# A change to a kernel

A Trainium2 kernel in Tile. Each change is traced through the code before it is run; then its result is given, and at the end why.

## The inputs

From the reference program:

~~~python
D_MODEL = 1024
BATCH = 1
SEQ = 1024
DEPTH = 2
N_META = 16
D_RNN = D_MODEL
LRU_HEADS = 16
LRU_HEAD_DIM = D_RNN // LRU_HEADS
CONV_A = 4
LRU_C = 8.0
D_CONV = D_MODEL
CONV_B = 3
N_GROUPS = 4
EXPERTS_PER_GROUP = 8
N_EXPERTS = N_GROUPS * EXPERTS_PER_GROUP
TOP_K = 2
D_EXPERT = D_MODEL // 2
BLK = 128
N_MIXERS = 2
N_A_LAYERS = (DEPTH + 1) // 2
N_B_LAYERS = DEPTH // 2
ALPHA = (2.0 * DEPTH) ** 0.25
BETA = (8.0 * DEPTH) ** -0.25
LN_EPS = 1e-5
kernel_name = "hybrid_rglru_shortconv_hmoe_deepnorm"
_drawn_inputs = setup_inputs
def setup_inputs(seed: int = 0) -> dict:
    key = jax.random.key(seed)
    ks = jax.random.split(key, 24)
    def nrm(k, shape, scale):
        return jax.random.normal(k, shape, jnp.float32) * scale
    u = jax.random.uniform(ks[10], (N_A_LAYERS, D_RNN), jnp.float32, 0.9, 0.999)
    a0 = u ** (1.0 / LRU_C)
    lru_lambda = jnp.log(a0) - jnp.log1p(-a0)
    return {
        "x": nrm(ks[0], (BATCH, SEQ, D_MODEL), 1.0),
        "meta_tokens": nrm(ks[1], (N_META, D_MODEL), 1.0),
        "lru_w_in": nrm(ks[2], (N_A_LAYERS, D_MODEL, 2 * D_RNN), D_MODEL ** -0.5),
        "lru_conv_w": nrm(ks[3], (N_A_LAYERS, CONV_A, D_RNN), CONV_A ** -0.5),
        "lru_conv_b": nrm(ks[4], (N_A_LAYERS, D_RNN), 0.01),
        "lru_w_a": nrm(ks[5], (N_A_LAYERS, LRU_HEADS, LRU_HEAD_DIM, LRU_HEAD_DIM), LRU_HEAD_DIM ** -0.5),
        "lru_b_a": nrm(ks[6], (N_A_LAYERS, D_RNN), 0.01),
        "lru_w_i": nrm(ks[7], (N_A_LAYERS, LRU_HEADS, LRU_HEAD_DIM, LRU_HEAD_DIM), LRU_HEAD_DIM ** -0.5),
        "lru_b_i": nrm(ks[8], (N_A_LAYERS, D_RNN), 0.01),
        "lru_lambda": lru_lambda,
        "lru_w_out": nrm(ks[9], (N_A_LAYERS, D_RNN, D_MODEL), BETA * D_RNN ** -0.5),
        "sc_w_in": nrm(ks[11], (N_B_LAYERS, D_MODEL, 3 * D_CONV), D_MODEL ** -0.5),
        "sc_conv_w": nrm(ks[12], (N_B_LAYERS, CONV_B, D_CONV), CONV_B ** -0.5),
        "sc_w_out": nrm(ks[13], (N_B_LAYERS, D_CONV, D_MODEL), BETA * D_CONV ** -0.5),
        "moe_w_group": nrm(ks[14], (DEPTH, D_MODEL, N_GROUPS), D_MODEL ** -0.5),
        "moe_b_group": nrm(ks[15], (DEPTH, N_GROUPS), 0.01),
        "moe_w_expert": nrm(ks[16], (DEPTH, D_MODEL, N_EXPERTS), D_MODEL ** -0.5),
        "moe_b_expert": nrm(ks[17], (DEPTH, N_GROUPS, EXPERTS_PER_GROUP), 0.01),
        "moe_w_gate": nrm(ks[18], (DEPTH, N_EXPERTS, D_MODEL, D_EXPERT), D_MODEL ** -0.5),
        "moe_w_up": nrm(ks[19], (DEPTH, N_EXPERTS, D_MODEL, D_EXPERT), D_MODEL ** -0.5),
        "moe_w_down": nrm(ks[20], (DEPTH, N_EXPERTS, D_EXPERT, D_MODEL), BETA * D_EXPERT ** -0.5),
        "ln_g": 1.0 + nrm(ks[21], (DEPTH, 2, D_MODEL), 0.02),
        "ln_b": nrm(ks[22], (DEPTH, 2, D_MODEL), 0.02),
    }
def setup_inputs(seed=0):
    import zlib
    import numpy as np
    out = dict(_drawn_inputs(seed))
    spreads = {}
    factors = {'meta_tokens': 2.791,
     'lru_conv_b': 3.072,
     'lru_b_a': 49.766,
     'lru_b_i': 52.925,
     'moe_b_group': 29.095,
     'moe_b_expert': 8.0}
    for name, (base, spread) in spreads.items():
        noise = np.random.default_rng([zlib.crc32(name.encode()), seed]).standard_normal(out[name].shape)
        drawn = base * np.exp(spread * noise) if base else spread * noise
        out[name] = __import__('jax').numpy.asarray(drawn.astype(out[name].dtype))
    for name, factor in factors.items():
        out[name] = (out[name] * factor).astype(out[name].dtype)
    return out
~~~

## The kernel

This version passes the check below. Parts that the changes do not touch are left out, as marked.

~~~python
import math
from contextlib import ExitStack
import concourse.bass as bass
import concourse.tile as tile
from concourse import mybir
from concourse.bass import ds
from concourse.masks import make_identity
from concourse._compat import with_exitstack
F32 = mybir.dt.float32
F32R = mybir.dt.float32r
BF = mybir.dt.bfloat16
I32 = mybir.dt.int32
AF = mybir.ActivationFunctionType
OP = mybir.AluOpType
AX = mybir.AxisListType
D = 1024
S = 1024
NM = 16
T = S + NM
KD = D // 128
NG = 4
NE = 32
F = 512
KF = F // 128
SLOT = 128
ALPHA = math.sqrt(2.0)
EPS = 1e-5
PAGE = 1040
NPAGES = 45
BIG = 1 << 20
META = 8
BLOCKS = [[[META, 0, 1], [2], [3], [4], [5], [6], [7]], [[0, 1, 2], [3], [4], [5], [6], [7]]]
ROUTES = [[[META, 0, 1], [2, 3, 4], [5, 6], [7]], [[0, 1, 2], [3, 4], [5, 6], [7]]]
# ... lines 34 to 36 left out
def hybrid(ctx, tc, x, meta_tokens, lru_w_in, lru_conv_w, lru_conv_b, lru_w_a, lru_b_a, lru_w_i, lru_b_i,
# ... lines 38 to 41 left out
    NLV = -(-(S + 2) // SLOT) if cap == SLOT else -(-(S + 2 - cap) // SLOT) + 1
    NCOL = NLV * NE
    NOV = (2 * (S + 2)) // SLOT if cap == SLOT else 64
    cst = ctx.enter_context(tc.tile_pool(name="cst", bufs=1))
    pgs = ctx.enter_context(tc.tile_pool(name="pgs", bufs=1))
    sml = ctx.enter_context(tc.tile_pool(name="sml", bufs=2))
    psp = ctx.enter_context(tc.tile_pool(name="psp", bufs=1, space=bass.MemoryType.PSUM))
    drm = ctx.enter_context(tc.tile_pool(name="drm", bufs=1, space=bass.MemoryType.DRAM))
    ctx.enter_context(tc.manual_schedule())
    V, A, P, PE, SP = nc.vector, nc.scalar, nc.gpsimd, nc.tensor, nc.sync
    A_LIVE, B_LIVE, OUT_LIVE = NPAGES - 15, NPAGES - 9, NPAGES - 10
    live = [0]
    spacer = cst.tile([1, 1], F32, name="spacer")
    def page(dt=F32, name="pg"):
        live[0] += 1
        assert live[0] <= NPAGES, f"{live[0]} pages at {name}"
        return pgs.tile([128, PAGE], dt, name=name, tag="pg", bufs=NPAGES)
    def free(*ts):
        live[0] -= len(ts)
    def bank(name="bk"):
        return psp.tile([128, 512], F32, name=name, tag="bk", bufs=8)
    def f(ap):
        return ap.bitcast(F32)
    def split(src, hi, lo, eng=V):
        A.activation(hi, src, AF.Copy)
        eng.tensor_tensor(lo, src, f(hi), op=OP.subtract)
    def dump(name, ap):
        if name in dbg:
            SP.dma_start(dbg[name], ap)
    items = []
    def item(src, shape):
        items.append(dict(src=src, shape=shape))
        return len(items) - 1
    def wcol(w, c0, n):
        return w[:, c0:c0 + n].rearrange("(k p) n -> p k n", p=128)
    def wrow(w, r0, nk):
        return w[r0:r0 + 128 * nk, :].rearrange("(k p) n -> p k n", p=128)
# ... lines 79 to 84 left out
    def moe_items(l):
        for e in range(NE + 1):
            if e < NE:
                gate_it[l, e] = [item(wrow(moe_w_gate[l, e], 256 * j, 2), (2, F)) for j in range(4)]
            if e > 0:
                down_it[l, e - 1] = [item(wrow(moe_w_down[l, e - 1], 128 * j, 1), (1, D)) for j in range(4)]
            if e < NE:
                up_it[l, e] = [item(wrow(moe_w_up[l, e], 256 * j, 2), (2, F)) for j in range(4)]
# ... lines 93 to 99 left out
    def load_next():
        it = items[n_loaded[0]]
        k, n = it["shape"]
        it["raw"] = page(name="wraw")
        it["v"] = lambda t: t[:, :k * n].rearrange("p (k n) -> p k n", k=k)
        SP.dma_start(it["v"](it["raw"]), it["src"])
        n_loaded[0] += 1
    def split_next(eng):
        if n_loaded[0] == n_split[0]:
            load_next()
        it = items[n_split[0]]
        it["hi"], it["lo"] = page(F32R, "whi"), page(F32R, "wlo")
        w = it["shape"][0] * it["shape"][1]
        split(it["raw"][:, :w], it["hi"][:, :w], it["lo"][:, :w], eng)
        free(it["raw"])
        it["h"], it["l"] = it["v"](it["hi"]), it["v"](it["lo"])
        n_split[0] += 1
    limit = [wo_it[-1] + 1]
    def pump(maxlive):
        while live[0] < maxlive and n_loaded[0] < limit[0]:
            load_next()
    def need(i, ahead=1, eng=V):
        while n_split[0] <= min(i + ahead, limit[0] - 1):
            split_next(eng)
        return items[i]
    def drop(i):
        free(items[i]["hi"], items[i]["lo"])
    ident = cst.tile([128, 128], F32, name="ident")
    make_identity(nc, ident)
    xt = {}
    def load_x(j):
        xt[j] = page(name="xt")
        if j == 8:
            SP.dma_start(xt[j][:NM, :D], meta_tokens)
        else:
            SP.dma_start(xt[j][:, :D], x[0, 128 * j:128 * j + 128, :])
    for j in (8, 0, 1):
# ... lines 137 to 157 left out
    par = cst.tile([128, 136], F32, name="par")
    hb2 = cst.tile([128, 2, KD], F32, name="hb2")
    ecst = cst.tile([128, KD], F32, name="ecst")
    V.memset(ecst, math.e)
    mhalf = cst.tile([128, 1], F32, name="mhalf")
# ... lines 163 to 165 left out
    h2d = drm.tile([S, D], F32, name="h2d")
    iota32, iota32b, vmask, thr = (cst.tile([128, n], F32, name=nm) for nm, n in
                                   (("iota32", NE), ("iota32b", NE), ("vmask", 1), ("thr", 16)))
    tri, ones = (cst.tile([128, 128], BF, name=nm) for nm in ("tri", "ones"))
    xg = [cst.tile([128, D], F32, name=f"xg{i}") for i in range(2)]
    wsum = [cst.tile([128, NG + NE], F32, name=f"ws{l}") for l in range(2)]
    jpg = []
    def small_constants():
        for nm, w in (("a", lru_w_a), ("i", lru_w_i)):
# ... lines 175 to 177 left out
            for s in range(2):
                P.dma_start(tv[64 * s:64 * s + 64, :, 64 * s:64 * s + 64],
                            w[0].rearrange("(c s) d e -> s d c e", s=2)[s])
            gw_raw.append(t)
        P.iota(iota32, pattern=[[1, NE]], base=0, channel_multiplier=0, allow_small_or_imprecise_dtypes=True)
        jpg.append(page(name="jp"))
        jp = jpg[0][:, :128]
        P.iota(jp, pattern=[[1, 128]], base=0, channel_multiplier=-1, allow_small_or_imprecise_dtypes=True)
        V.memset(ones, 1.0)
        P.iota(thr, pattern=[[SLOT, 16]], base=cap, channel_multiplier=0, allow_small_or_imprecise_dtypes=True)
        for l in range(2):
            rows = S + (2 if l == 0 else 0)
            r = cst.tile([128, 9, 2, 4], F32, name=f"rec{l}")
            V.memset(r, 0.0)
            ri = r.bitcast(I32)
            for w, st in ((0, 0), (1, rows)):
# ... lines 194 to 196 left out
                P.iota(ri[:, o:o + 8, :, w], pattern=[[128, 8], [st, 2]], base=0, channel_multiplier=1)
            recs.append(r)
            w = cst.tile([128, KD, NG + NE], F32, name=f"wr{l}")
            P.dma_start(w[:, :, :NG], moe_w_group[l].rearrange("(k p) n -> p k n", p=128))
            P.dma_start(w[:, :, NG:], moe_w_expert[l].rearrange("(k p) n -> p k n", p=128))
            wr.append(w)
            b = cst.tile([128, NG + NE], F32, name=f"rb{l}")
            bg, be = moe_b_group[l], moe_b_expert[l]
            P.dma_start(b[:, :NG], bass.AP(tensor=bg.tensor, offset=bg.offset, ap=[[0, 128], [1, NG]]))
            P.dma_start(b[:, NG:], bass.AP(tensor=be.tensor, offset=be.offset, ap=[[0, 128], [1, NE]]))
            rbias.append(b)
            tabs.append(drm.tile([SLOT * NCOL, 4], F32, name=f"tab{l}"))
            hdr.append(drm.tile([rows, D], F32, name=f"hd{l}"))
            ysd.append(drm.tile([2 * rows, D], F32, name=f"ys{l}"))
# ... lines 211 to 220 left out
    def late_constants():
        jp = jpg[0]
        V.tensor_scalar(iota32b, iota32, 64.0, None, op0=OP.add)
        V.tensor_scalar(tri, jp[:, :128], 0.0, None, op0=OP.is_gt)
        V.tensor_scalar(vmask, jp[:, 0:1], -2.0, None, op0=OP.is_gt)
        free(jp)
    lnp = {}
    def load_ln(l, n):
        for key, w in (("g", ln_g), ("b", ln_b)):
            t = page(name="ln" + key)
            src = w[l, n]
            SP.dma_start(t[:, :D], bass.AP(tensor=src.tensor, offset=src.offset, ap=[[0, 128], [1, D]]))
            lnp[key] = t
    def ln_stats(s, dst, n=128):
        st = sml.tile([128, 2, 6], F32, name="bnst", bufs=3)
        for i in range(2):
            V.bn_stats(st[:n, i], s[:n, 512 * i:512 * i + 512])
        mv = sml.tile([128, 2], F32, name="bnmv", bufs=4)
        V.bn_aggr(mv[:n], st[:n])
        ve = sml.tile([128, 1], F32, name="ve", bufs=4)
        V.tensor_scalar(ve[:n], mv[:n, 1:2], EPS, None, op0=OP.add)
        rs = sml.tile([128, 1], F32, name="rs", bufs=6)
        P.tensor_tensor(rs[:n], ve[:n], mhalf[:n], op=OP.pow)
        dst["mv"], dst["rs"] = mv, rs
    def ln_shift(d, n=128):
        nb = sml.tile([128, 1], F32, name="nb", bufs=6)
        V.scalar_tensor_tensor(nb[:n], d["mv"][:n, 0:1], -1.0, d["rs"][:n], op0=OP.mult, op1=OP.mult)
        d["nb"] = nb
    def ln_normal(s, d, n=128):
        ln_shift(d, n)
        A.activation(s[:n, :D], s[:n, :D], AF.Identity, bias=d["nb"][:n], scale=d["rs"][:n])
    def ln_affine(s, h, e0, e1):
        e0.tensor_tensor(s[:, :D], s[:, :D], lnp["g"][:, :D], op=OP.mult)
        e1.tensor_tensor(h[:, :D], s[:, :D], lnp["b"][:, :D], op=OP.add)
    def skew(n, stages):
        return [(lambda st=st, i=t - st: stages[st](i)) for t in range(n + len(stages) - 1)
                for st in reversed(range(len(stages))) if 0 <= t - st < n]
    macc = {}
    def transposes(src):
        bks = []
        for a in range(2):
            bk = bank("tr")
            for i in range(4):
                k = 4 * a + i
                PE.transpose(bk[:, 128 * i:128 * i + 128], src[:, 128 * k:128 * k + 128], ident)
            bks.append(bk)
        return bks
    def sm(shape, name, dt=F32, bufs=1):
        return sml.tile([128] + shape, dt, name=name, bufs=bufs)
    def route_logits(l, m, i, hT, st):
        if i == 0:
            st["lg"] = bank("lg")
        v = hT[:, :D].rearrange("p (k n) -> p k n", k=KD)
        n = NG + NE
        for k in range(KD):
            PE.matmul(st["lg"][:, n * i:n * i + n], v[:, k], wr[l][:, k, :], start=k == 0, stop=k == KD - 1)
    def route_pick(l, m, pos, tiles, nrm, st):
        n = NG + NE
        L, sh = sm([m, n], "L"), sm([m, n], "Lsh")
        for i, j in enumerate(tiles):
            V.scalar_tensor_tensor(sh[:, i], wsum[l], nrm[j]["nb"], rbias[l], op0=OP.mult, op1=OP.add)
        for i, j in enumerate(tiles):
            V.scalar_tensor_tensor(L[:, i], st["lg"][:, n * i:n * i + n], nrm[j]["rs"], sh[:, i],
                                   op0=OP.mult, op1=OP.add)
        g4 = L[:, :, :NG]
        def bc(ap, w):
            return ap[:, :, None].to_broadcast([128, m, w])
        def row(ap, w):
            return ap[:, None, :w].to_broadcast([128, m, w])
# ... lines 290 to 295 left out
        def gate_steps():
            V.tensor_scalar(rg, tg, -1.0, 1.0, op0=OP.mult, op1=OP.add)
            yield
            V.reciprocal(rg, rg)
            yield
            V.scalar_tensor_tensor(tg, tg, 1.0, rg, op0=OP.add, op1=OP.mult)
            yield
            V.tensor_reduce(sg, tg, axis=AX.X, op=OP.add)
            yield
            V.reciprocal(sg, sg)
            yield
# ... lines 307 to 316 left out
        for i in range(2):
# ... lines 318 to 320 left out
            if i == 0:
                next(gates, None)
            else:
                V.tensor_tensor(dv[:, 0], vals[:, 0], vals[:, 1], op=OP.subtract)
                A.activation(dv[:, 1], dv[:, 0], AF.Tanh, scale=-0.5)
# ... lines 326 to 333 left out
        M = sm([m, NE], "M", BF, bufs=2)
        V.tensor_tensor(M, oh[:, 0], oh[:, 1], op=OP.add)
        if META in tiles:
            i = tiles.index(META)
            V.tensor_scalar(M[:, i], M[:, i], vmask, None, op0=OP.mult)
        st["M"] = M
# ... lines 340 to 343 left out
    scat = []
    def route_send(l, m, pos, tiles, st):
        oh, ix, M = st["oh"], st["ix"], st["M"]
        rk = bank("rk")
        prev = macc.get(l)
        for i in range(m):
            o = rk[:, NE * i:NE * i + NE]
            PE.matmul(o, tri, M[:, i], start=True, stop=prev is None and i == 0)
            for q in range(i):
                PE.matmul(o, ones, M[:, q], start=False, stop=prev is None and q == i - 1)
            if prev is not None:
                PE.matmul(o, ones, prev, start=False, stop=True)
        acc = sm([NE], "macc", BF, bufs=2)
        parts = [M[:, i] for i in range(m)] + ([prev] if prev is not None else [])
        V.tensor_tensor(acc, parts[0], parts[1], op=OP.add)
        for p in parts[2:]:
# ... lines 360 to 376 left out
        V.scalar_tensor_tensor(di, lv, float(NE - SLOT * NCOL), r2, op0=OP.mult, op1=OP.add)
        for t, j in enumerate(tiles):
            n = 2 if j == META else 128
            for i in range(2):
                P.memset(spacer, 0.0)
                dm = P.indirect_dma_start(out=tabs[l], out_offset=bass.IndirectOffsetOnAxis(ap=di[:n, i, t:t + 1], axis=0),
                                          in_=recs[l][:n, pos + t, i, :], in_offset=None)
                for o in scat:
                    tc.declare_no_dep(dm.ins, o.ins, reason="rows of other slots")
                scat.append(dm)
    def overflow_list(l):
        ps = bank("cnt")
        PE.matmul(ps[:, :NE], ones, macc[l], start=True, stop=True)
        cnt = cst.tile([1, NE], F32, name="cnt", tag="cnt", bufs=1)
        V.tensor_copy(cnt, ps[0:1, :NE])
# ... lines 392 to 395 left out
        nb = cst.tile([1, 3, NE], F32, name="nbx", tag="nbx", bufs=1)
        V.tensor_reduce(nb[:, 0], lev, axis=AX.X, op=OP.add)
        one = cst.tile([1, NE], F32, name="one1", tag="one1", bufs=1)
# ... lines 399 to 401 left out
        el = cst.tile([1, 2, NOV], F32, name="el", tag="el", bufs=1)
# ... lines 403 to 417 left out
        li = cst.tile([1, 2, NOV], I32, name=f"li{l}")
        V.tensor_copy(li, el)
        nn = cst.tile([1, 1], I32, name=f"nn{l}")
        V.tensor_copy(nn, nb[:, 1, NE - 1:NE])
        return li, nn
    def overflow(l, li, nn, rows):
        n = nc.values_load(nn[0:1, 0:1], min_val=0, max_val=NOV)
        with tc.For_i(0, n, 1) as i:
# ... lines 426 to 432 left out
            P.indirect_dma_start(out=og[:, :D], out_offset=None, in_=hdr[l],
                                 in_offset=bass.IndirectOffsetOnAxis(ap=tbi[:, 0:1], axis=0),
                                 bounds_check=rows - 1, oob_is_err=False)
            xT, hp, y = page(name="oxT"), page(name="ohp"), page(name="oy")
            ow = [page(name="ow") for _ in range(2)]
            nw = [0]
            def wload(src, k):
                wp = ow[nw[0] % 2][:, :D].rearrange("p (k n) -> p k n", k=k)
                nw[0] += 1
                SP.dma_start(wp, src)
                return wp
# ... lines 444 to 447 left out
            gu = []
            for w in (moe_w_gate, moe_w_up):
                bk = bank("ogu")
                for j in range(4):
                    wv = wload(w[l, ds(e, 1), 256 * j:256 * j + 256, :].rearrange("o (k p) n -> p (o k) n", p=128), 2)
                    for k in range(2):
                        PE.matmul(bk, xv[:, 2 * j + k], wv[:, k], start=j + k == 0, stop=j == 3 and k == 1)
                gu.append(bk)
            hb, hT = hp[:, :F], hp[:, F:2 * F]
            A.activation(hb, gu[0], AF.Silu)
            V.tensor_tensor(hb, hb, gu[1], op=OP.mult)
            bk = bank("otr")
            for q in range(KF):
                PE.transpose(bk[:, 128 * q:128 * q + 128], hb[:, 128 * q:128 * q + 128], ident)
            V.tensor_copy(hT, bk)
            for q in range(KF):
                wv = wload(moe_w_down[l, ds(e, 1), 128 * q:128 * q + 128, :].rearrange("o p n -> p o n"), 1)
                for a in range(2):
                    PE.matmul(tb2[a], hT[:, 128 * q:128 * q + 128], wv[:, 0, 512 * a:512 * a + 512],
                              start=q == 0, stop=q == KF - 1)
            for a in range(2):
                V.tensor_scalar(y[:, 512 * a:512 * a + 512], tb2[a], tb[:, 2:3], None, op0=OP.mult)
            P.indirect_dma_start(out=ysd[l], out_offset=bass.IndirectOffsetOnAxis(ap=tbi[:, 1:2], axis=0),
                                 in_=y[:, :D], in_offset=None, bounds_check=2 * rows - 1, oob_is_err=False)
            free(xT, hp, y, og, *ow)
    def moe(l, rows, ahead):
        tab = cst.tile([128, NE, 4], F32, name=f"tabs{l}")
        tv = tab.bitcast(I32)
        SP.dma_start(tab.rearrange("p e w -> p (e w)"),
                     tabs[l].rearrange("(s c) w -> s (c w)", s=SLOT)[:, :NE * 4])
        X = {}
        def gather(e):
            P.indirect_dma_start(out=xg[e % 2], out_offset=None, in_=hdr[l],
                                 in_offset=bass.IndirectOffsetOnAxis(ap=tv[:, e, 0:1], axis=0),
                                 bounds_check=rows - 1, oob_is_err=False)
        def xpose(e):
            xh, xl = page(F32R, "xh"), page(F32R, "xl")
            for a, bk in enumerate(transposes(xg[e % 2])):
                split(bk, xh[:, 512 * a:512 * a + 512], xl[:, 512 * a:512 * a + 512])
            X[e] = (xh, xl)
        def proj(e, its, bk, part=range(4)):
            xh, xl = X[e]
            for j in part:
                it = need(its[j], LEAD)
                for k in range(2):
                    kk = 2 * j + k
                    sl = slice(128 * kk, 128 * kk + 128)
                    PE.matmul(bk, xh[:, sl], it["h"][:, k], start=kk == 0, stop=False)
                    PE.matmul(bk, xl[:, sl], it["h"][:, k], start=False, stop=False)
                    PE.matmul(bk, xh[:, sl], it["l"][:, k], start=False, stop=kk == KD - 1)
                drop(its[j])
                pump(MOE_LIVE)
        LEAD, MOE_LIVE = 3, NPAGES - 10
        HB = {}
        def act(e, gb, ub):
            hb = sm([F], "hb")
            A.activation(hb, gb, AF.Silu)
            V.tensor_tensor(hb, hb, ub, op=OP.mult)
            HB[e] = hb
        def hpose(e):
            bk = bank("htr")
            hb = HB.pop(e)
            for q in range(KF):
                PE.transpose(bk[:, 128 * q:128 * q + 128], hb[:, 128 * q:128 * q + 128], ident)
            hp = page(F32R, "hp")
            split(bk, hp[:, :F], hp[:, F:2 * F])
            HB[e] = hp
        ysc = []
        def down(e):
            hp = HB.pop(e)
            hh, hl = hp[:, :F], hp[:, F:2 * F]
            yb = [bank("yb") for _ in range(2)]
            for q in range(KF):
                it = need(down_it[l, e][q], LEAD)
                sl = slice(128 * q, 128 * q + 128)
                for st, w in ((hh, "h"), (hl, "h"), (hh, "l")):
                    for a in range(2):
                        PE.matmul(yb[a], st[:, sl], it[w][:, 0, 512 * a:512 * a + 512],
                                  start=q == 0 and st is hh and w == "h", stop=q == KF - 1 and w == "l")
                drop(down_it[l, e][q])
                pump(MOE_LIVE)
            free(hp)
            y = page(name="y")
            for a in range(2):
                A.activation(y[:, 512 * a:512 * a + 512], yb[a], AF.Copy, scale=tab[:, e, 2:3])
            P.memset(spacer, 0.0)
            st = P.indirect_dma_start(out=ysd[l], out_offset=bass.IndirectOffsetOnAxis(ap=tv[:, e, 1:2], axis=0),
                                      in_=y[:, :D], in_offset=None, bounds_check=2 * rows - 1, oob_is_err=False)
            free(y)
            for o in ysc:
                tc.declare_no_dep(st.ins, o.ins, reason="rows of other slots")
            ysc.append(st)
        gather(0)
        gather(1)
        overflow(l, *overflow_list(l), rows)
        xpose(0)
        gather(2)
        pump(MOE_LIVE)
        for e in range(NE + 1):
            if e < NE:
                gb = bank("gb")
                proj(e, gate_it[l, e], gb, range(3))
            if e > 0:
                hpose(e - 1)
            if e < NE:
                proj(e, gate_it[l, e], gb, range(3, 4))
            if e > 0:
                down(e - 1)
            if e < NE:
                if e + 1 < NE:
                    xpose(e + 1)
                    if e + 3 < NE:
                        gather(e + 3)
                ub = bank("ub")
                proj(e, up_it[l, e], ub)
                free(*X.pop(e))
                if e == NE - 1:
                    ahead()
                act(e, gb, ub)
    def router(l):
        n = NG + NE
        cols = [par[:, c0 + 8 * l:c0 + 8 * l + 8] for c0 in (104, 120)]
        for i, c_ in enumerate(cols):
            t = page(name="gb")
            v = t[:, :D].rearrange("p (k n) -> p k n", k=KD)
            V.tensor_copy(v, c_[:, :, None].to_broadcast([128, KD, 128]))
            yield
            bk = bank("rb")[:, :n]
            for k in range(KD):
                PE.matmul(bk, v[:, k], wr[l][:, k, :], start=k == 0, stop=k == KD - 1)
            free(t)
            if i == 0:
                V.tensor_copy(wsum[l], bk)
            else:
                V.tensor_tensor(rbias[l], rbias[l], bk, op=OP.add)
            yield
        V.tensor_tensor(wr[l], wr[l], cols[0][:, :, None].to_broadcast([128, KD, n]), op=OP.mult)
    def gsplit(hi, lo, src, a, b):
        split(src[:, a:b], hi[:, a:b], lo[:, a:b])
    def out_proj(l, gp, its, resid, cuts, last_chunk, upto):
        UNIT = 1.3
        seq = sum(BLOCKS[l], [])
        todo, clk, cnt = [], [0.0], [0]
        gs, res, nrm, hts, st, ys = {}, {}, {}, {}, {}, {}
        group = {j: r for r in ROUTES[l] for j in r}
        def at(t, fn, *args):
            cnt[0] += 1
            todo.append((t, cnt[0], fn, args))
        def run(upto):
            while True:
                due = sorted(x_ for x_ in todo if x_[0] <= upto)
                if not due:
                    return
                todo.remove(due[0])
                due[0][2](*due[0][3])
        def fetch(j):
            res[j] = page(name="res")
            resid(j, res[j])
        def whole(j):
            gs[j] = (page(F32R, "gh"), page(F32R, "gl"))
            gsplit(*gs[j], gp[j], 0, D)
            free(gp[j])
        def s1(j, halves=range(2)):
            for a in halves:
                sl = slice(512 * a, 512 * a + 512)
                V.scalar_tensor_tensor(res[j][:, sl], res[j][:, sl], ALPHA, ys[j][a], op0=OP.mult, op1=OP.add)
        def s2(j):
            nrm[j] = {}
            ln_stats(res[j], nrm[j])
        def s3(j):
            ln_normal(res[j], nrm[j])
            if j != seq[-1]:
                s4(j, P)
        def s4(j, eng):
            ln_affine(res[j], res[j], eng, eng)
            n = 2 if j == META else 128
            P.dma_start(hdr[l][128 * j:128 * j + n, :], res[j][:n, :D])
            free(res[j])
        def tr(j, halves=range(2)):
            if j not in hts:
                hts[j] = page(name="hTr")
            for a in halves:
                bk = bank("tr")
                for i in range(4):
                    k = 4 * a + i
                    PE.transpose(bk[:, 128 * i:128 * i + 128], res[j][:, 128 * k:128 * k + 128], ident)
                A.activation(hts[j][:, 512 * a:512 * a + 512], bk, AF.Copy)
        def lg(j):
            r = group[j]
            route_logits(l, len(r), r.index(j), hts[j], st.setdefault(r[0], {}))
            free(hts[j])
        def pick(r):
            route_pick(l, len(r), seq.index(r[0]), r, nrm, st[r[0]])
        def send(r):
            route_send(l, len(r), seq.index(r[0]), r, st[r[0]])
        first = BLOCKS[l][0]
        for j in first:
            gs[j] = (page(F32R, "gh"), page(F32R, "gl"))
            gsplit(*gs[j], gp[j], 0, cuts[0])
        need(its[0], 2, P)
        late = last_chunk()
        have = [0]
        def finish():
            for _ in late[have[0]]:
                pass
            for j in first:
                gsplit(*gs[j], gp[j], *cuts[have[0]:have[0] + 2])
            have[0] += 1
            if have[0] == len(late):
                free(*(gp[j] for j in first))
        for bi, tiles in enumerate(BLOCKS[l]):
            for j in tiles:
                ys[j] = [bank("wo") for _ in range(2)]
            last = bi == len(BLOCKS[l]) - 1
            for a, k in [(a, k) for a in range(2) for k in range(KD)] if last else [(None, k) for k in range(KD)]:
                it = need(its[k], 3, P) if bi == 0 else items[its[k]]
                if bi == 0 and have[0] < len(late) and 128 * k == cuts[have[0]]:
                    finish()
                halves = range(2) if a is None else [a]
                for j in tiles:
                    gh, gl = (x_[:, 128 * k:128 * k + 128] for x_ in gs[j])
                    for stt, w, sp_ in ((gh, "h", k == 0), (gl, "h", False), (gh, "l", False)):
                        for b in halves:
                            PE.matmul(ys[j][b], stt, it[w][:, 0, 512 * b:512 * b + 512], start=sp_,
                                      stop=k == KD - 1 and w == "l")
                if a == 1:
                    drop(its[k])
                clk[0] += UNIT * len(tiles) * len(halves) / 2
                if a == 0 and k == KD - 1:
                    s1(tiles[0], [0])
                if a == 1 and k == 2:
                    tr(tiles[0], [0])
                if bi == 0 and 4 <= k < 4 + len(first):
                    fetch(first[k - 4])
                if bi == 0 and k == KD - 1:
                    load_ln(l, 0)
                    limit[0] = upto
                for _ in range(4):
                    if bi == 0 and have[0] < len(late) and next(late[have[0]], None) is None:
                        finish()
                        break
                if not last and k == (KD - 1 if bi == 0 else 3):
                    for j in BLOCKS[l][bi + 1]:
                        whole(j)
                        fetch(j)
                run(clk[0])
                if bi:
                    pump(OUT_LIVE)
            for j in tiles:
                free(*gs[j])
            t0 = clk[0]
            for i, j in enumerate(tiles):
                t1 = t0 + 3.0 * i
                half = ([1],) if last else ()
                at(t1, s1, j, *half)
                at(t1 + 0.1, s2, j)
                at(t1 + 2.6, tr, j, *half)
                at(t1 + 4.0, s3, j)
                r = group[j]
                at(t1 + 4.5, lg, j)
                if j == r[-1]:
                    at(t1 + 6.0, pick, r)
                    at(t1 + 12.0 + len(r), send, r)
        pump(OUT_LIVE)
        run(1e9)
        s4(seq[-1], V)
        free(lnp["g"], lnp["b"])
        scat.clear()
        pump(OUT_LIVE)
    def nrow(j):
        return 2 if j == META else 128
    def load_h(l, j):
        t = page(name="hres")
        SP.dma_start(t[:nrow(j), :D], hdr[l][128 * j:128 * j + nrow(j), :])
        return t
    def combine(l, order):
        rows = S + (2 if l == 0 else 0)
        y, st = {}, {}
        def load(j):
            n = nrow(j)
            y[j] = [page(name="cy") for _ in range(2)]
            for q in range(2):
                SP.dma_start(y[j][q][:n, :D], ysd[l][q * rows + 128 * j:q * rows + 128 * j + n, :])
            if j not in order:
                order[j] = load_h(l, j)
        def pair(j):
            a, b = (t[:nrow(j), :D] for t in y[j])
            if l == 0:
                P.tensor_tensor(a, a, b, op=OP.add)
            else:
                st[j] = [bank("cb") for _ in range(2)]
                for h in range(2):
                    for q, t in enumerate((a, b)):
                        PE.matmul(st[j][h], ident, t[:, 512 * h:512 * h + 512], start=q == 0, stop=q == 1)
            free(y[j][1])
        def add(j):
            n = nrow(j)
            s = order[j][:n, :D]
            if l == 0:
                V.scalar_tensor_tensor(s, s, ALPHA, y[j][0][:n, :D], op0=OP.mult, op1=OP.add)
            else:
                for h in range(2):
                    sl = slice(512 * h, 512 * h + 512)
                    V.scalar_tensor_tensor(s[:, sl], s[:, sl], ALPHA, st[j][h], op0=OP.mult, op1=OP.add)
            free(y[j][0])
            st[j] = {}
            ln_stats(s, st[j], n)
        def norm(j):
            ln_normal(order[j], st[j], nrow(j))
        return load, pair, add, norm
    GRP = [(0, 272), (272, 656), (656, 1040)]
    xh = [page(F32R, "xTh") for _ in range(KD)]
    xl = [page(F32R, "xTl") for _ in range(KD)]
    def x_group(g):
        lo_, hi_ = GRP[g]
        mem = [(8, NM, 0)] if g == 0 else []
        mem += [(j, 128, NM + 128 * j) for j in range(8) if lo_ <= NM + 128 * j < hi_]
        for k in range(KD):
            bk = bank("xtr")
            for j, n, t0 in mem:
                PE.transpose(bk[:, t0 - lo_:t0 - lo_ + n], xt[j][:n, 128 * k:128 * k + 128], ident[:n, :n])
            split(bk[:, :hi_ - lo_], xh[k][:, lo_:hi_], xl[k][:, lo_:hi_])
        for j, _, _ in mem:
            free(xt[j])
    def in_proj(it, hh, hl, grps, bks):
        for k in range(KD):
            for st, mv in (("h", hh), ("h", hl), ("l", hh)):
                for g in grps:
                    a, b = GRP[g]
                    PE.matmul(bks[g][:, :b - a], it[st][:, k], mv[k][:, a:b],
                              start=k == 0 and st == "h" and mv is hh, stop=k == KD - 1 and st == "l")
    def params():
        bk = bank("par")
        PE.transpose(bk[:, :104], par_r, ident[:104, :104])
        PE.transpose(bk[:, 104:136], par_r2, ident[:32, :32])
        V.tensor_copy(par, bk[:, :136])
        free(par_pg)
        lam = par[:, 56:64]
        w1, w2, w3 = (cst.tile([128, KD], F32, name=f"sp{i}") for i in range(3))
        A.activation(w1, lam, AF.Abs)
        V.tensor_scalar(w1, w1, -1.0, None, op0=OP.mult)
        P.tensor_tensor(w2, ecst, w1, op=OP.pow)
        V.tensor_scalar(w1, w2, 2.0, None, op0=OP.add)
        V.reciprocal(w1, w1)
        V.tensor_tensor(w1, w1, w2, op=OP.mult)
        V.tensor_tensor(w2, w1, w1, op=OP.mult)
        V.tensor_scalar(w3, w2, 1.0 / 17, 1.0 / 15, op0=OP.mult, op1=OP.add)
        for q in (13, 11, 9, 7, 5, 3, 1):
            V.tensor_tensor(w3, w3, w2, op=OP.mult)
            V.tensor_scalar(w3, w3, 1.0 / q, None, op0=OP.add)
        V.tensor_tensor(w3, w3, w1, op=OP.mult)
        V.tensor_scalar(w1, lam, -1.0, 0.0, op0=OP.mult, op1=OP.max)
        V.scalar_tensor_tensor(w3, w3, 2.0, w1, op0=OP.mult, op1=OP.add)
        V.tensor_scalar(w1, w3, 2.0, None, op0=OP.mult)
        V.tensor_scalar(w2, w3, -4.0, None, op0=OP.mult)
        V.tensor_scalar(hb2, par[:, 40:56].rearrange("p (a c) -> p a c", a=2), 0.5, None, op0=OP.mult)
        return w1, w2
    def par_col(r0, c):
        return par[:, r0 + c:r0 + c + 1]
    def lru_evac(c, bks):
        u2, xc = page(name="u2"), page(name="xc")
        for g, (a, b) in enumerate(GRP):
            A.activation(u2[:, a:b], bks[g][:, :b - a], AF.Copy)
            A.activation(xc[:, a:b], bks[g][:, :b - a], AF.Identity, bias=par_col(32, c), scale=par_col(24, c))
        return u2, xc
    def lru_conv(c, u2, xc):
        for q in (1, 2, 3):
            V.scalar_tensor_tensor(xc[:, q:T], u2[:, :T - q], par_col(24 - 8 * q, c), xc[:, q:T],
                                   op0=OP.mult, op1=OP.add)
        free(u2)
        ch, cl = page(F32R, "xch"), page(F32R, "xcl")
        split(xc[:, :T], ch[:, :T], cl[:, :T])
        return xc, ch, cl
    def lru_gelu_evac(bks):
        u1, sq = page(name="u1"), page(name="sq")
        for g, (a, b) in enumerate(GRP):
            A.activation(u1[:, a:b], bks[g][:, :b - a], AF.Copy)
            A.activation(sq[:, a:b], bks[g][:, :b - a], AF.Square, scale=math.sqrt(G1))
        return u1, sq
    def lru_gelu(u1, sq):
        V.scalar_tensor_tensor(sq[:, :T], sq[:, :T], G0, u1[:, :T], op0=OP.add, op1=OP.mult)
        A.activation(sq[:, :T], sq[:, :T], AF.Tanh)
        yield True
        V.scalar_tensor_tensor(u1[:, :T], sq[:, :T], 1.0, u1[:, :T], op0=OP.add, op1=OP.mult)
        free(sq)
        yield True
    def lru_gate(c, b0, ch, cl):
        wh, wl = gw["ai"[b0]]
        sl = slice(128 * c, 128 * c + 128)
        bks = [bank("gt") for _ in GRP]
        for st, mv in ((wh, ch), (wh, cl), (wl, ch)):
            for g, (a, b) in enumerate(GRP):
                PE.matmul(bks[g][:, :b - a], st[:, sl], mv[:, a:b], start=st is wh and mv is ch, stop=st is wl)
        if b0:
            free(ch, cl)
# ... lines 843 to 846 left out
    def lru_decay(c, r, sp, d, q):
        A.activation(d[:, :T], r[:, :T], AF.Exp, bias=sp[1][:, c:c + 1], scale=sp[1][:, c:c + 1])
        A.activation(r[:, :T], r[:, :T], AF.Tanh, bias=sp[0][:, c:c + 1], scale=sp[0][:, c:c + 1])
        V.tensor_scalar(d[:, :T], d[:, :T], 0.5, 0.5, op0=OP.mult, op1=OP.add)
        yield True
        V.scalar_tensor_tensor(q[:, :T], r[:, :T], 1.0, d[:, :T], op0=OP.add, op1=OP.mult)
        yield True
        V.scalar_tensor_tensor(d[:, :T], q[:, :T], 2.0, d[:, :T], op0=OP.subtract, op1=OP.mult)
        yield True
        V.tensor_tensor(q[:, :T], r[:, :T], d[:, :T], op=OP.mult)
        V.tensor_tensor(d[:, :T], q[:, :T], d[:, :T], op=OP.mult)
        yield True
    def lru_scan(c, xc, u1, r, gi, d, q):
# ... lines 860 to 871 left out
        for j in (META, 0, 1, 2, 3, 4, 5, 6, 7):
            t0 = NM - 2 if j == META else NM + 128 * j
            V.scalar_tensor_tensor(gp[j][:, 128 * c:128 * c + 128], u1[:, t0:t0 + 128], 0.5, r[:, t0:t0 + 128],
                                   op0=OP.mult, op1=OP.mult)
# ... lines 876 to 880 left out
    w0, w1 = need(u2_it[0], 0), need(u1_it[0], 0)
    ba, bb = [bank("ip") for _ in GRP], [bank("ip") for _ in GRP]
    for g in range(3):
        if g:
# ... lines 885 to 889 left out
        in_proj(w1, xh, xl, [g], bb)
    drop(u2_it[0])
    drop(u1_it[0])
    need(u1_it[1], 0)
    u2 = lru_evac(0, ba)
# ... lines 895 to 899 left out
    def drain(*gens):
        for g_ in gens:
            for _ in g_:
                pass
    def chain(*gens):
        for g_ in gens:
            yield from g_
# ... lines 907 to 909 left out
    for c in range(KD):
        if c >= 2:
            next(small, None)
        ba = [bank("ip") for _ in GRP]
        in_proj(need(u2_it[c + 1], 2), xh, xl, range(3), ba)
        drop(u2_it[c + 1])
        u2 = lru_evac(c + 1, ba)
        if c >= 2:
# ... lines 918 to 923 left out
        ncv = lru_conv(c + 1, *u2)
        bb = [bank("ip") for _ in GRP]
        in_proj(need(u1_it[c + 1], 1), xh, xl, range(3), bb)
        drop(u1_it[c + 1])
        if c + 2 == KD:
            cv = ncv
# ... lines 930 to 948 left out
        def rest():
            d_, q_ = page(name="d"), page(name="q")
            yield from lru_gelu(*u1)
            yield from lru_decay(c, r, sp, d_, q_)
            yield from lru_scan(c, cv[0], u1[0], r, gi, d_, q_)
        return [scan, rest()]
    def resid0(j, r):
        if j == META:
            SP.dma_start(r[:2, :D], meta_tokens[NM - 2:NM, :])
            SP.dma_start(r[2:128, :D], x[0, 0:126, :])
        else:
            SP.dma_start(r[:, :D], x[0, 128 * j:128 * j + 128, :])
    out_proj(0, gp, wo_it, resid0, [768, 896, D], last_chunk, sc_it[1][0] + 1)
# ... lines 962 to 966 left out
    order = {}
    def ahead(l, tiles):
        order.update((j, load_h(l, j)) for j in tiles)
    moe(0, S + 2, lambda: ahead(0, [META, 0, 1, 2, 3]))
    if "ys0" in dbg:
# ... lines 972 to 974 left out
    GRP = [(0, 258), (258, 642), (642, 1026)]
    MEM = [[META, 0, 1], [2, 3, 4], [5, 6, 7]]
    seq = sum(MEM, [])
    hh = [page(F32R, "hTh") for _ in range(KD)]
    hl = [page(F32R, "hTl") for _ in range(KD)]
    def h_group(g):
        lo_, hi_ = GRP[g]
        for k in range(KD):
            bk = bank("htr")
            for j in MEM[g]:
                n = 2 if j == META else 128
                t0 = 0 if j == META else 2 + 128 * j
                PE.transpose(bk[:, t0 - lo_:t0 - lo_ + n], order[j][:n, 128 * k:128 * k + 128], ident[:n, :n])
            t = page(name="hev")
            A.activation(t[:, :hi_ - lo_], bk[:, :hi_ - lo_], AF.Identity, bias=par_col(96, k), scale=par_col(88, k))
# ... lines 990 to 993 left out
    def h_store(j):
        s = order[j]
        P.tensor_tensor(s[:, :D], s[:, :D], lnp["g"][:, :D], op=OP.mult)
        P.tensor_tensor(s[:, :D], s[:, :D], lnp["b"][:, :D], op=OP.add)
        P.dma_start(h2d[128 * j:128 * j + 128, :], s[:, :D])
        free(s)
    stores = list(range(8))
    zt, gp = {}, {}
    def sc_evac(c, q, g, bk):
        a, b = GRP[g]
        if q == 0:
            if g == 0:
                zt[c] = page(name="v")
            A.activation(zt[c][:, a:b], bk[:, :b - a], AF.Copy)
        elif q == 1:
            V.tensor_tensor(zt[c][:, a:b], bk[:, :b - a], zt[c][:, a:b], op=OP.mult)
    def sc_conv(c):
        z = zt[c]
        zc = page(name="zc")
        V.tensor_scalar(zc[:, :S], z[:, 2:S + 2], par_col(80, c), None, op0=OP.mult)
        V.scalar_tensor_tensor(zc[:, :S], z[:, 1:S + 1], par_col(72, c), zc[:, :S], op0=OP.mult, op1=OP.add)
        V.scalar_tensor_tensor(zc[:, :S], z[:, 0:S], par_col(64, c), zc[:, :S], op0=OP.mult, op1=OP.add)
        free(z)
        zt[c] = zc
    def sc_gate(c, bks):
        zc = zt.pop(c)
        for j in range(8):
            if c == 0:
                gp[j] = page(name="g")
            g = next(i for i, m in enumerate(MEM) if j in m)
            o = 2 + 128 * j - GRP[g][0]
            V.tensor_tensor(gp[j][:, 128 * c:128 * c + 128], zc[:, 128 * j:128 * j + 128], bks[g][:, o:o + 128],
                            op=OP.mult)
            if j % 3 == 2:
                yield True
        free(zc)
# ... lines 1030 to 1033 left out
    def h_part(g):
        h_group(g)
        for (c, q), it in zip(first, ws):
            bk = bank("ip")
            in_proj(it, hh, hl, [g], {g: bk})
            evacs.append((c, q, g, bk))
    evacs = []
    AHEAD = 5
    for i in range(len(seq) + 4):
        for q in (range(AHEAD) if i == 0 else [i + AHEAD - 1]):
            if q < len(seq):
                load(seq[q])
        if i < len(seq):
            pair(seq[i])
        if 2 <= i < len(seq) + 2:
            add(seq[i - 2])
        if 3 <= i < len(seq) + 3:
            norm(seq[i - 3])
        if i % 3 == 2:
            while evacs:
                sc_evac(*evacs.pop(0))
        if i >= 6 and i % 3 == 0:
            h_part(i // 3 - 2)
    while evacs:
# ... lines 1058 to 1060 left out
    for c, q in first:
        drop(sc_it[c][q])
    for c in range(KD):
        for q in range(3):
            if (c, q) not in first:
                b_ = [bank("ip") for _ in GRP]
                in_proj(need(sc_it[c][q]), hh, hl, range(3), b_)
                drop(sc_it[c][q])
                for g in range(3):
                    sc_evac(c, q, g, b_[g])
            if q == 1:
                sc_conv(c)
            pump(B_LIVE - (8 if c < 2 else 0))
            if stores:
                h_store(stores.pop(0))
                if not stores:
                    free(lnp["g"], lnp["b"])
        if c == KD - 1:
            free(*hh, *hl)
        else:
            for _ in sc_gate(c, b_):
                pass
    def resid1(j, r):
        SP.dma_start(r[:, :D], h2d[128 * j:128 * j + 128, :])
    out_proj(1, gp, so_it, resid1, [896, D], lambda: [sc_gate(KD - 1, b_)], len(items))
    order = {}
    moe(1, S, lambda: ahead(1, range(4)))
    load, pair, add, norm = combine(1, order)
    def last(j):
        h = page(name="h")
        ln_affine(order[j], h, V, P)
        SP.dma_start(out[0, 128 * j:128 * j + 128, :], h[:, :D])
        free(order[j], h)
# ... lines 1094 to 1097 left out
    for j in range(10):
# ... lines 1099 to 1103 left out
        if j >= 2:
            last(j - 2)
_INS = ['x', 'meta_tokens', 'lru_w_in', 'lru_conv_w', 'lru_conv_b', 'lru_w_a', 'lru_b_a', 'lru_w_i', 'lru_b_i',
        'lru_lambda', 'lru_w_out', 'sc_w_in', 'sc_conv_w', 'sc_w_out', 'moe_w_group', 'moe_b_group', 'moe_w_expert',
        'moe_b_expert', 'moe_w_gate', 'moe_w_up', 'moe_w_down', 'ln_g', 'ln_b']
_OUTS = [((1, 1024, 1024), 'float32')]
def kernel(**inputs):
# ... lines 1111 to 1114 left out
    from concourse.bass_utils import run_bass_kernel_spmd as _run
    nc = _bacc.Bacc("TRN2", target_bir_lowering=False, num_devices=1)
    arrays, args = {}, []
    for name in _INS:
        a = _np.ascontiguousarray(inputs[name])
        arrays[f"in_{name}_dram"] = a
        args.append(nc.dram_tensor(f"in_{name}_dram", a.shape, _mybir.dt.from_np(a.dtype), kind="ExternalInput").ap())
    for i, (shape, dtype) in enumerate(_OUTS):
        dt = _mybir.dt.from_np(_np.dtype(dtype))
        args.append(nc.dram_tensor(f"out_{i}_dram", shape, dt, kind="ExternalOutput").ap())
# ... lines 1125 to 1129 left out
~~~

## The check

Each version is built for the chip and then run in the instruction-level simulator with its race detector on. The run must end, and the outputs must be finite and agree with the reference within bounds. A version can fail by a data race, a semaphore race, a deadlock, NaN or inf, wrong values, a read of memory that it has not written, or a refusal by the build. The simulator fills memory that was never written with NaN and refuses most reads of bytes that still belong to an earlier tile. Tile gives a tile its slot at its first write; tiles of one tag take their slots in the order in which the code first writes them, while other ready work may be reordered; a deadlock over slots is found when the kernel is built.

## Change 1, to the kernel above

~~~diff
--- before.py
+++ after.py
@@ -585,7 +585,7 @@
     def gsplit(hi, lo, src, a, b):
         split(src[:, a:b], hi[:, a:b], lo[:, a:b])
     def out_proj(l, gp, its, resid, cuts, last_chunk, upto):
-        UNIT = 1.3
+        UNIT = 0.22
         seq = sum(BLOCKS[l], [])
         todo, clk, cnt = [], [0.0], [0]
         gs, res, nrm, hts, st, ys = {}, {}, {}, {}, {}, {}
@@ -655,28 +655,37 @@
             have[0] += 1
             if have[0] == len(late):
                 free(*(gp[j] for j in first))
+        final, nb_ = seq[-1], len(BLOCKS[l])
         for bi, tiles in enumerate(BLOCKS[l]):
-            for j in tiles:
-                ys[j] = [bank("wo") for _ in range(2)]
-            last = bi == len(BLOCKS[l]) - 1
+            last = bi == nb_ - 1
+            if not last:
+                for j in tiles + ([final] if bi == nb_ - 2 else []):
+                    ys[j] = [bank("wo") for _ in range(2)]
             for a, k in [(a, k) for a in range(2) for k in range(KD)] if last else [(None, k) for k in range(KD)]:
                 it = need(its[k], 3, P) if bi == 0 else items[its[k]]
                 if bi == 0 and have[0] < len(late) and 128 * k == cuts[have[0]]:
                     finish()
-                halves = range(2) if a is None else [a]
+                work = []
+                k0, k1 = k == 0, k == KD - 1
                 for j in tiles:
                     gh, gl = (x_[:, 128 * k:128 * k + 128] for x_ in gs[j])
-                    for stt, w, sp_ in ((gh, "h", k == 0), (gl, "h", False), (gh, "l", False)):
-                        for b in halves:
-                            PE.matmul(ys[j][b], stt, it[w][:, 0, 512 * b:512 * b + 512], start=sp_,
-                                      stop=k == KD - 1 and w == "l")
+                    for b in range(2) if a is None else [a]:
+                        work += [(j, b, gh, "h", k0 and not last, False), (j, b, gl, "h", False, k1 and last)]
+                        if not last:
+                            work.append((j, b, gh, "l", False, k1))
+                if bi == nb_ - 2:
+                    work += [(final, b, gs[final][0][:, 128 * k:128 * k + 128], "l", k0, False) for b in range(2)]
+                for j, b, stt, w, beg, end in work:
+                    PE.matmul(ys[j][b], stt, it[w][:, 0, 512 * b:512 * b + 512], start=beg, stop=end)
+                if bi == nb_ - 2:
+                    free(it["lo"])
                 if a == 1:
-                    drop(its[k])
-                clk[0] += UNIT * len(tiles) * len(halves) / 2
+                    free(it["hi"])
+                clk[0] += UNIT * len(work)
                 if a == 0 and k == KD - 1:
-                    s1(tiles[0], [0])
-                if a == 1 and k == 2:
-                    tr(tiles[0], [0])
+                    s1(final, [0])
+                if a == 1 and k == 3:
+                    tr(final, [0])
                 if bi == 0 and 4 <= k < 4 + len(first):
                     fetch(first[k - 4])
                 if bi == 0 and k == KD - 1:
@@ -686,8 +695,8 @@
                     if bi == 0 and have[0] < len(late) and next(late[have[0]], None) is None:
                         finish()
                         break
-                if not last and k == (KD - 1 if bi == 0 else 3):
-                    for j in BLOCKS[l][bi + 1]:
+                if bi < nb_ - 2 and k == (KD - 1 if bi == 0 else 3):
+                    for j in BLOCKS[l][bi + 1] + ([final] if bi == nb_ - 3 else []):
                         whole(j)
                         fetch(j)
                 run(clk[0])
~~~

### Trace

1. Hunks in order.
   - `UNIT` goes from 1.3 to 0.22 and is now multiplied by a count of matmuls. It touches only the emission clock `clk`.
   - `final`, `nb_`: `ys[final]` (two PSUM tiles of tag `bk`) is created with block `nb_-2`. The low-weight products of `final` move there, and the last block keeps only the `gh·h` and `gl·h` products.
   - `drop(its[k])` is replaced by `free(it["lo"])` in block `nb_-2` and `free(it["hi"])` at `a == 1`.
   - `s1` and `tr` now name `final`; the early `tr` moves from k 2 to k 3.
   - `whole` and `fetch` of `final` (tag `pg`) move to block `nb_-3`.

2. Trips for l=0. `BLOCKS[0]` has seven blocks, so `nb_` is 7 and `final` is 7.
   - bi 0: 3 tiles × 2 halves × 3 products = 18 matmuls, clock 3.96 per k.
   - bi 1 to 4: 6 matmuls, 1.32 per k, 10.56 per block.
   - bi 5: 6 + 2 = 8 matmuls, 1.76 per k, 14.08 in all.
   - bi 6: 2 matmuls per (a, k), 0.44 each, 7.04 over 16 trips. The old length was 16 × 0.65 = 10.4.
   - For l=1 `nb_` is 6, and the same roles fall on bi 3, 4 and 5.

3. Is every product of tile 7 still summed once? In bi 5 the lines `work += [(final, b, gs[final][0]..., "l", k0, False)...]` give `gh·lo` for 8 k and both halves. In bi 6 each (a, k) gives `gh·h` and `gl·h`. That equals the removed triple. For ordinary tiles `not last` appends the `gh, "l"` entry with stop at k 7. The set is complete.

4. Are the start flags right? For tile 7, k 0 of bi 5 carries start=True once per half, and the halves are separate `bank` tiles of 512 fp32, one full bank each. In bi 6 `k0 and not last` is False, so the first `gh·h` accumulates. By the Trainium skill's PSUM page, a `first_mm` clears the bits of its own bank only, and a matmul without it adds where the bit is set. Tile 6's starts hit other banks. The stop comes at k 7 with `gl`, for a 0 and then a 1. The half read by `s1(final, [0])` is therefore complete when that line is emitted.

5. Are the operands there first? `whole(7)` and `fetch(7)` run at bi 4, k 3, since `BLOCKS[l][5] + [final]` is `[6, 7]`. `gs[7]` is first read at bi 5, k 0. `bi < nb_ - 2` stops a second `whole(7)` at bi 5. `gp[7]` is filled by the late chunks, which are finished during bi 0. For l=1, `resid1` reads `h2d`, whose eight stores are emitted before `out_proj`.

6. Are pages freed before a later read? `it["lo"]` is last used by `work` in that same k of bi 5, ahead of the `free`. `it["hi"]` is used at a 0 and a 1 and counted off at a 1. `gs[7]` is counted off by the loop after bi 6. Each object is subtracted exactly once.

7. Page count. `pump(OUT_LIVE)` stops at 35. At bi 4, k 3, `whole(6)` takes it to 37, then 36; `fetch` 37; `whole(7)` 39, then 38; `fetch` 39. A pending `hTr` makes 40, which the 45 of `NPAGES` allows. In bi 5 eight `lo` pages come off and pump refills to 35. After the function, pump again leaves at most 35, so `overflow` has the same room as before.

8. PSUM slots by emission. On entry to bi 5: `ys[5]` 2, `ys[6]` 2, `ys[7]` 2 make 6, because `s1(5)` runs only after k 0. The `lg` bank of group [2,3,4] is read by `pick` at t0+6, inside bi 4, which lasts 10.56. Later in bi 5: `ys[6]` 2, `ys[7]` 2, `lg` of [5,6] 1, and one of `tr` or `rk`, total 6. In bi 6: `ys[6]` 2 until k 0 is issued, `ys[7]` 2, `lg`, `tr`. All are below 8.

9. The early half. `s1(final, [0])` at a 0, k 7 writes `res[7][:, :512]`. `tr(final, [0])` at a 1, k 3 transposes k 0 to 3, columns 0 to 511, which is the half already written. The queued `s1` and `tr` take `[1]`. `s2`, which reads all of `res`, follows at t1+0.1. `s3` overwrites in place at t1+4.0, after the second `tr` at t1+2.6. Tile orders these accesses through its tracking.

10. Does the shorter last block reorder the routing events? Let T be the end of bi 5. `send` of [5,6] is queued at T + 12 + 2 = T+14. Tile 7 has t1 = T+7.04, so `pick` of [7] is at T+13.04. The old value was T+10.4+6 = T+16.4. So `pick([7])` is now emitted before `send([5,6])`, an order that no earlier group has: group [2,3,4] sends at +15, and the next pick comes later than +20.

11. What does that overlap touch? `send` reads `st["oh"]`, `st["ix"]` and `st["M"]`. `M` is `sm([m, NE], "M", BF, bufs=2)`, so two groups fit. The tiles behind `oh` and `ix` are created in left-out lines of `route_pick`. With one buffer, the new `pick` would need a slot whose last reader is emitted later on the same VectorE, and that is a slot deadlock. The count is not printed, so this stays open. The printed companion `M`, which crosses from pick to send in the same way, has two.

12. Other state across the swap. `st` is keyed by `r[0]`, so groups 5 and 7 do not overwrite each other. `lg` of [5,6] is read by its pick at T+6, before `lg(7)` at T+11.54. `rs` and `nb` have 6 buffers against three tiles. `mv` has 4 and is read by `ln_shift`. `macc` changes only in `send`, and sends remain in the order T+14, T+20.04, so the ranks chain as before.

13. Timing of bi 0: 3.96 per k against 3.9, with the chunk calls still driven by k and `cuts`. The queued events run after the same emission points or adjacent ones. No dependency is declared away by the diff; `declare_no_dep` is untouched.

14. Weighing. The arithmetic, start flags, page counts and bank counts close. The riskiest printed access is the last block accumulating with start=False onto `ys[7]`; it is closed by `k0` in the `final` entries of bi 5 and by the exclusive banks. The one open risk is step 10's inverted pick and send over the buffers of `oh` and `ix`, which would surface as a slot deadlock at build. The printed `bufs=2` on `M` leans against it but does not settle it. The forecast is a pass, with deadlock as the main alternative.

Verdict before the run: it passes the check (chance of passing: 64 in 100).

### Result

The version passed the check.

## Why change 1 passed

A near version read memory that it had not written, or went out of bounds:

~~~text
RuntimeError: Attempt to read data for psum tensor wo_2376 (id: 126) accessed memory that's potentially conflicting with
  - ip_2231 (line 62, id: 118)
~~~

From that version to this one:

~~~diff
--- before.py
+++ after.py
@@ -667,18 +667,15 @@
                     finish()
                 work = []
+                k0, k1 = k == 0, k == KD - 1
                 for j in tiles:
                     gh, gl = (x_[:, 128 * k:128 * k + 128] for x_ in gs[j])
                     for b in range(2) if a is None else [a]:
-                        work += [(j, b, gh, "h"), (j, b, gl, "h")]
+                        work += [(j, b, gh, "h", k0 and not last, False), (j, b, gl, "h", False, k1 and last)]
                         if not last:
-                            work.append((j, b, gh, "l"))
+                            work.append((j, b, gh, "l", False, k1))
                 if bi == nb_ - 2:
-                    work += [(final, b, gs[final][0][:, 128 * k:128 * k + 128], "l") for b in range(2)]
-                for j, b, stt, w in work:
-                    ends = (gl, "h") if last else (gh, "l")
-                    PE.matmul(ys[j][b], stt, it[w][:, 0, 512 * b:512 * b + 512],
-                              start=k == 0 and (j == final) == (w == "l") and not (j == final and last) and
-                              (j == final or stt is gh),
-                              stop=k == KD - 1 and stt is ends[0] and w == ends[1] and (last or j != final))
+                    work += [(final, b, gs[final][0][:, 128 * k:128 * k + 128], "l", k0, False) for b in range(2)]
+                for j, b, stt, w, beg, end in work:
+                    PE.matmul(ys[j][b], stt, it[w][:, 0, 512 * b:512 * b + 512], start=beg, stop=end)
                 if bi == nb_ - 2:
                     free(it["lo"])
~~~

The place that could most easily break is the start flag of each PSUM bank. The change builds a list `work` first and issues the matmuls afterwards, so a flag must not depend on loop variables that have moved on. In this version every tuple carries its own: `k0 and not last` for `gh` with `"h"`, and `k0` for the early low products of `final`. Each half of each tile thus gets exactly one start, and tile 7 gets none in the last block, so its low products survive.

The near version computed `stt is gh` in the second loop. There `gh` is the slice of the last tile in `tiles`. In the first block, `[META, 0, 1]`, the test is false for META and 0, so their banks never get a start. Their first matmul then accumulates onto bytes of an earlier tile. The message fits: a read for `wo_2376` meets `ip_2231`, an in-projection bank of the same tag. It names no matmul, so META or 0 is the likely one. Blocks of one tile would have passed that test.

The rule comes from the code and the message. The Trainium skill's PSUM page adds that a matmul without `first_mm` adds where the bit is set.

On a chip. No chip run of this version is shown, and a pass in the simulator leaves that open.

The trace in hindsight. The forecast was right. Step 4 decided it, with step 3: one start per bank, then accumulation.

Step 13 is false where it says queued events run at "the same emission points or adjacent ones". In the last block `pick` of [5,6] at T+6 moves from trip 10 (6.5) to trip 14 (6.16), and `lg` of tile 6 at T+4.5 from trip 7 (4.55) to trip 11 (4.84).

The inversion in step 10 recounts correctly: 13.04 before 14. Step 11 rested on left-out buffer counts of `oh` and `ix`; the result settles that no slot deadlock follows. Step 5 also leaned on the partly left-out `last_chunk`.

To carry over. When matmuls are gathered into a list and issued in a later loop, check that each start and stop flag is fixed when its entry is built, and count one start per accumulation in a PSUM bank, over all the blocks that add to it, for a block of several tiles as well as for a block of one.
